# A change to a kernel

A Trainium2 kernel in raw Bass. Each change is traced through the code before it is run; then its result is given, and at the end why.

## The inputs

From the reference program:

~~~python
D_MODEL = 1024
BATCH = 1
SEQ = 512
DEPTH = 2
D_FF = 2816
EPS = 1e-6
FOURIER_GROUPS = 8
FOURIER_GROUP_DIM = 128
FOURIER_WIDTH = FOURIER_GROUPS * FOURIER_GROUP_DIM
DIL_PAIRS = ((128, 1), (512, 4), (2048, 16))
DIL_HEADS_PER_GROUP = 2
DIL_HEAD_DIM = 64
DIL_HEADS = DIL_HEADS_PER_GROUP * len(DIL_PAIRS)
DIL_WIDTH = DIL_HEADS * DIL_HEAD_DIM
DIL_OUT_WIDTH = DIL_HEADS_PER_GROUP * DIL_HEAD_DIM
DIFF_HEADS = 4
DIFF_HEAD_DIM = 64
DIFF_QK_WIDTH = DIFF_HEADS * 2 * DIFF_HEAD_DIM
DIFF_V_DIM = 2 * DIFF_HEAD_DIM
DIFF_V_WIDTH = DIFF_HEADS * DIFF_V_DIM
SUBLN_EPS = 1e-5
Q_BLOCK = 128
IN_WIDTH = FOURIER_WIDTH + 3 * DIL_WIDTH + 2 * DIFF_QK_WIDTH + DIFF_V_WIDTH
N_BRANCHES = 3
NUM_BUCKETS = 32
MAX_DISTANCE = 1024
N_BIAS_HEADS = DIL_HEADS + DIFF_HEADS
NEG_INF = -1e30
DEPTH_2 = 1
MEM_LEN = 256
ATTN_HEADS = 8
ATTN_KV_HEADS = 2
ATTN_HEAD_DIM = 64
ATTN_GROUP = ATTN_HEADS // ATTN_KV_HEADS
WINDOW = 128
ATTN_BLOCK = 128
ROPE_THETA = 10000.0
DN_HEADS = 4
def setup_inputs(seed=0):
    out = dict(first_inputs(seed))
    for name, value in second_inputs(seed + 1).items():
        if name != "x":
            out[name + "_2"] = value
    return out
def setup_inputs(seed=0):
    import zlib
    import numpy as np
    out = dict(_drawn_inputs(seed))
    spreads = {}
    factors = {'b_gate': 7.071,
     'g_dn_out_2': 4.432,
     'attn_sink_2': 8.0,
     'g_mix_post_2': 3.453,
     'g_cross_pre_2': 4.494,
     'g_mem_2': 2.917,
     'g_cross_post_2': 13.168,
     'g_ffn_pre_2': 11.047,
     'g_ffn_post_2': 22.847}
    for name, (base, spread) in spreads.items():
        noise = np.random.default_rng([zlib.crc32(name.encode()), seed]).standard_normal(out[name].shape)
        drawn = base * np.exp(spread * noise) if base else spread * noise
        out[name] = __import__('jax').numpy.asarray(drawn.astype(out[name].dtype))
    for name, factor in factors.items():
        out[name] = (out[name] * factor).astype(out[name].dtype)
    return out
~~~

## The kernel

This version passes the check below. Parts that the changes do not touch are left out, as marked.

~~~python
from contextlib import ExitStack, contextmanager
import numpy as np
import concourse.bass as bass
from concourse import mybir
F32 = mybir.dt.float32
F32R = mybir.dt.float32r
I32 = mybir.dt.int32
ALU = mybir.AluOpType
ACT = mybir.ActivationFunctionType
AX = mybir.AxisListType
ds = bass.ds
P = 128
S = 512
D = 1024
KT = D // P
LAYERS = 2
FF_PARTS = (6, 8, 8)
LANE_JOBS = 454
EPS = 1e-6
def tile(t, k, n=S):
    if isinstance(k, int):
        return t[:, k, 0:n]
    return t[:, ds(k, 1), 0:n].rearrange("p o n -> p (o n)")
class Count:
# ... lines 25 to 29 left out
    def now(self, key):
        value = self.n.get(key, self.first.get(key, 0))
        for reg, per in self.loops:
            if per.get(key, 0):
                value = reg * per[key] + value
        return value
    def up(self, key, by=1):
        self.n[key] = self.n.get(key, self.first.get(key, 0)) + by
        return by
    def next(self, key, by=1):
        self.up(key, by)
        return self.now(key)
    def take(self, key):
        value = self.now(key)
        self.up(key)
        return value
# ... lines 46 to 65 left out
DN_TILES = 12
# ... lines 67 to 157 left out
def ffn_jobs(gate, up, down):
    out, f0 = [], 0
    for n in FF_PARTS:
        cols = slice(f0 * P, (f0 + n) * P)
        pair = np.stack([weight_jobs(gate[:, cols]), weight_jobs(up[:, cols])], 1)
# ... lines 163 to 165 left out
def build(nc, jobs, x_in, small_in, mem_in, pos_in, rel_in, lam_in, dft_in, hot_in, eye_in,
          window_in, chunk_in, swap_in, rows8_in, out):
    NJ = jobs.shape[0]
    with ExitStack() as ctx:
        def sb(name, shape, dt=F32):
            return ctx.enter_context(nc.sbuf_tensor(name, shape, dt))
        def sem(name):
            return ctx.enter_context(nc.semaphore(name))
# ... lines 174 to 179 left out
        m_hi = sb("m_hi", [P, KT, S], F32R)
        m_lo = sb("m_lo", [P, KT, S], F32R)
        T = sb("T", [P, 8, S])
        gr, sg, ur, hf, xsq, acc, std = (T[:, i] for i in range(7))
        rs = sb("rs", [P, S])
        ones = sb("ones", [P, P])
        pt = sb("pt", [P, 30, S])
        tab = sb("tab", [P, BIAS_COLS])
        eye = sb("eye", [P, P])
        stats = sb("stats", [P, 416])
# ... lines 190 to 196 left out
        eps = sb("eps", [P, 3])
        banks = ctx.enter_context(nc.psum_tensor("ps", [P, 8, S], F32))
        ps = [banks[:, i] for i in range(8)]
        x_in_part = [sem(f"x_in_part{i}") for i in range(4)]
        raw_full = [[sem(f"raw_full{i}_half{half}") for half in range(2)] for i in range(2)]
        hi_done = [sem(f"hi_done{i}") for i in range(2)]
        job_half = [sem(f"job_half{i}") for i in range(2)]
        lo_done = [sem(f"lo_done{i}") for i in range(2)]
        job_done = [sem(f"job_done{i}") for i in range(2)]
        evac = [sem(f"evac{i}") for i in range(2)]
        names = """loaded setup_in mixer_in mem_loaded tile_squared par_ready vec_ready vec_stored tab_full
            silu_done h_done m_hi_done m_ready square_done acc_step u_hi_done u_ready stat_done std_done
            dve_step act_step out_done z_full z_act folded middle_full middle_copied pq_full q_copied y_done vt_full vt_done sc_full sc_free
            max_done exp_done prob_done tr_full tr_copied pv_full pv_copied ut_full ut_copied
            rows_full rows_copied mixw_exp mixw_done shares_stored shares_in oT_done total_done
# ... lines 212 to 218 stand in the diff
         max_done, exp_done, prob_done, tr_full, tr_copied, pv_full, pv_copied, ut_full, ut_copied,
         rows_full, rows_copied, mixw_exp, mixw_done, shares_stored, shares_in, oT_done, total_done,
# ... lines 221 to 227 stand in the diff
        FIRST |= {"lo0": 2, "lo1": 2, "rope_done": 2, "dn_copied": 2, "rows_copied": 2, "z_act": 2, "y_done": 2}
        JOB = {f"{k}{s}": 1 for k in ("job", "evac") for s in range(2)}
        PJOB = {**JOB, "lo0": 2, "lo1": 2}
        AJOB = {**JOB, "raw0": 16, "raw1": 16, "slot0": 1, "slot1": 1, "half0": 1, "half1": 1}
        flat = pt[:, :, :].rearrange("p a n -> p (a n)")
        ident = eye[:, 0:P]
        QB, KB, VB, QC, KC, VC = 8, 11, 14, 17, 21, 25
        OC_OF = (18, 19, 20, 16)
        MIX = 12
        MIX_PART = 14
# ... lines 238 to 264 left out
        AQ, AK, AV, DQ, DK, DV, AB, DG, AO = 0, 4, 5, 6, 10, 14, 18, 19, 24
# ... lines 266 to 271 left out
        ktok = tabt[:, 0:4]
        chunk = tabt[:, 4:8].rearrange("p a n -> p (a n)")
        rows8 = pt[0:8, 28:30].rearrange("p a n -> p (a n)")
# ... lines 275 to 278 left out
        gcol = stats[:, 96:128].rearrange("p (c r) -> p c r", c=4)
        bcol = stats[:, 128:160].rearrange("p (c r) -> p c r", c=4)
# ... lines 281 to 283 left out
        LANE = [[T[:, i] for i in range(7)], [pt[:, i] for i in range(6)] + [pt[:, 23]]]
        chunk_terms = (chunk_terms0, chunk_terms1)
        chunk_mm, chunk_dve, chunk_act = (chunk_mm0, chunk_mm1), (chunk_dve0, chunk_dve1), (chunk_act0, chunk_act1)
        turned, turn_copied = (turned0, turned1), (turn_copied0, turn_copied1)
        rows_in, decay_done = (rows_in0, rows_in1), (decay_done0, decay_done1)
        cross_full, own_full, own_done = (cross_full0, cross_full1), (own_full0, own_full1), (own_done0, own_done1)
# ... lines 290 to 295 stand in the diff
        g_rows = pt[0:8, AB]
        STAGES = 17
        TILE_OF = (AK, AQ, AQ + 1, AQ + 2, AQ + 3, AV, DQ, DQ + 1)
# ... lines 299 to 316 left out
        def four(t):
            return t.rearrange("p (h n) -> p h n", h=4)
# ... lines 319 to 323 left out
        def lane_bank(d, name):
            return ps[4 * d + ("level", "b2", "b0", "own").index(name)]
# ... lines 326 to 353 left out
        def _(pool):
# ... lines 355 to 365 left out
            def lane_decays(d, s):
# ... lines 367 to 373 left out
                pool.tensor_tensor(dk, g_row, g[:, :, None].broadcast_to([P, 4, P]), ALU.subtract).then_inc(pool_step, 1)
                pool.wait_ge(pool_step, 2 * s + d + 1)
                pool.tensor_tensor(dk, dk, incl_mask(d)[:, None, :].broadcast_to([P, 4, P]), ALU.add).then_inc(chunk_terms[d], 1)
            def lane_low(s):
                solved = 15 * s - (1 if s else 0)
                if s < 3:
                    for d in range(2):
                        lane_decays(d, s)
                    for d in range(2):
                        pool.wait_ge(decay_done[d], s + 2)
                        pool.tensor_tensor(beta_of[d], beta_of[d], LANE[d][5], ALU.mult).then_inc(weights_ready[d], 1)
                for d in range(2):
                    ch = s if d == 0 else 3 - s
                    cs = slice(ch * P, ch * P + P)
                    pool.wait_ge(chunk_mm[d], solved + 11)
                    pool.tensor_tensor(four(LANE[d][0]), pt[:, DV:DV + 4, cs],
                                       bcol[:, ch, 4 * d:4 * d + 4][:, :, None].broadcast_to([P, 4, P]), ALU.mult).then_inc(values_ready[d], 1)
                for d in range(2 if s < 3 else 0):
                    ch = s if d == 0 else 3 - s
                    cs = slice(ch * P, ch * P + P)
                    pool.wait_ge(chunk_mm[d], solved + 13)
# ... lines 395 to 400 stand in the diff
            if NJ % 2:
                for half in range(2):
# ... lines 403 to 405 left out
        def _(pe):
            c = Count(FIRST)
            for s in range(2):
                pe.sem_inc(job_done[s], 1)
                pe.sem_inc(job_half[s], 1)
            def job(s, hi, lo, ks=range(KT), ready=None, n=S, stat=False):
                pe.wait_ge(evac[s], c.take(f"evac{s}"))
# ... lines 413 to 546 left out
            def v_tiles(g):
                pe.wait_ge(vt_done, c.take("vt_done"))
                for r in range(4):
                    src = flat[:, (VB * S - 64 + r * P):(VB * S + 64 + r * P)] if g == 0 else tokens(r, pt[:, VB + g])
# ... lines 551 to 728 left out
            def window_attention():
# ... lines 730 to 748 left out
                for u in range(16):
# ... lines 750 to 754 left out
                    pe.wait_ge(tr_copied, c.take("tr_copied"))
# ... lines 756 to 762 left out
                    pe.wait_ge(pv_copied, c.take("pv_copied"))
                    for m in range(2):
                        for n, k in enumerate(keys):
                            mm = pe.matmul(ps[5][:, 64 * m:64 * m + 64], T[:, 4 + m, n * P:n * P + P], v[:, k, 64 * m:64 * m + 64],
                                           start=n == 0, stop=n == len(keys) - 1)
# ... lines 768 to 774 stand in the diff
                        pe.wait_ge(pv_copied, c.now("pv_copied"))
# ... lines 776 to 810 stand in the diff
                if h == 0:
                    pe.wait_ge(oT_done, c.now("oT_done") + 4)
                    c.up("oT_done", 4)
                pe.wait_ge(ut_copied, c.take("ut_copied"))
                for r in range(4):
                    mm = pe.transpose(ps[7][:, r * P:r * P + P], pt[:, AO + r, h * P:h * P + P], ident)
                mm.then_inc(ut_full, c.up("ut_full"))
            def new_part(d, m):
# ... lines 819 to 831 left out
                mm.then_inc(chunk_mm[d], c.up(f"mm{d}"))
# ... lines 833 to 843 left out
            def update(d, m):
                xtc, ac, b2 = LANE[d][2][:, 256:512], LANE[d][4][:, 0:256], lane_bank(d, "b2")
# ... lines 846 to 857 left out
                mm.then_inc(chunk_mm[d], c.up(f"mm{d}"))
            def lane_pe(d, step, stage):
                ch = step if d == 0 else 3 - step
                cs = slice(ch * P, ch * P + P)
                nt, sd, xx, xt, a1, dk, st = (four(t) for t in LANE[d])
                level, b0, own, b2 = (four(lane_bank(d, n)[:, :]) for n in ("level", "b0", "own", "b2"))
                def done(mm):
                    mm.then_inc(chunk_mm[d], c.up(f"mm{d}"))
# ... lines 866 to 871 left out
                def turn_next(d):
                    pe.wait_ge(next_ready[d], c.next(f"next{d}"))
                    for h in range(4):
                        mm = pe.transpose(four(lane_bank(d, "level")[:, :])[:, h], four(LANE[d][0])[:, h], ident)
                    mm.then_inc(next_full[d], c.up(f"turn_next{d}"))
                def queries_state(d):
                    at = (step if d == 0 else 3 - step) * P
                    for h in range(4):
# ... lines 880 to 892 stand in the diff
                        ready(2 if m == 1 and step else 1)
                        turn(d, m)
                        if d == 1:
                            for lane in range(2):
                                pe.wait_ge(turn_copied[lane], c.next(f"turn_copied{lane}"))
                                new_part(lane, m)
                    elif half == 0:
                        ready()
                        new_part(d, m)
                        if m == 3 and d == 1 and step:
# ... lines 903 to 908 stand in the diff
                            after = (ch + 1 if d == 0 else ch - 1) * P
                            keys_by(DK, slice(after, after + P))
                    else:
                        ready(2 if d == 0 and m == 2 and step else 1)
# ... lines 913 to 918 stand in the diff
                    for h in range(4):
                        mm = pe.matmul(b0[:, h], xt[:, h], nt[:, h], start=True, stop=True)
# ... lines 921 to 945 left out
            def value_job(k):
                s = k % 2
                for half in range(2):
                    pe.wait_ge(lo_done[s], c.next(f"lo{s}"))
                    w = half_of(half)
                    for t in range(2):
                        tok = slice(t * P, t * P + P)
                        bank = value_bank(t, half)
# ... lines 954 to 959 left out
            def cross():
                ready = (u_ready, c.now("u"))
                c.up("u", 8)
                def scores(h, q2):
                    if q2 == 0:
                        for s in range(2):
                            pe.wait_ge(evac[s], c.now(f"evac{s}"))
                    pe.wait_ge(sc_free, c.take("sc_free"))
                    for q in range(2):
                        qs = slice((2 * q2 + q) * P, (2 * q2 + q) * P + P)
                        for k in range(2):
                            mm = pe.matmul(ps[2][:, q * 256:q * 256 + 256], pt[:, 2 * h + k, qs], pt[:, 8 + 2 * h + k, 0:256],
                                           start=k == 0, stop=k == 1)
                    mm.then_inc(sc_full, c.up("sc_full"))
                scores(0, 0)
                pe.wait_ge(vm_done, 1)
                for h in range(4):
                    for q2 in range(2):
                        if q2:
                            scores(h, 1)
                        if h < 3:
                            job(q2, m_hi, m_lo)
                        else:
                            part_of_job(q2, u_hi, u_lo, range(6), ready)
                        pe.wait_ge(prob_done, c.next("prob"))
                        pe.wait_ge(tr_copied, c.take("tr_copied"))
                        for q in range(2):
                            for t in range(2):
                                mm = pe.transpose(ps[4][:, t * 256 + q * P:t * 256 + q * P + P], T[:, 0, q * 256 + t * P:q * 256 + t * P + P], ident)
                        mm.then_inc(tr_full, c.up("tr_full"))
                    if h < 3:
                        scores(h + 1, 0)
                    pe.wait_ge(tr_copied, c.now("tr_copied"))
                    pe.wait_ge(pv_copied, c.take("pv_copied"))
                    for f in range(2):
                        for t in range(2):
                            mm = pe.matmul(ps[5 + f][:, :], vm(2 * h + f, t), T[:, 2 + t], start=t == 0, stop=t == 1)
                    mm.then_inc(pv_full, c.up("pv_full"))
                for s in range(2):
                    part_of_job(s, u_hi, u_lo, range(6, KT), ready)
# ... lines 1000 to 1013 left out
        def _(act):
# ... lines 1015 to 1019 left out
            def split(s, half):
                if half == 0:
                    act.wait_ge(raw_full[s][0], c.next(f"raw{s}", 16))
                    act.wait_ge(job_half[s], c.take(f"half{s}"))
                else:
                    act.wait_ge(raw_full[s][1], c.now(f"raw{s}"))
                    act.wait_ge(job_done[s], c.take(f"slot{s}"))
                act.activation(w_hi[:, s, half_of(half)], raw[:, s, half_of(half)], ACT.Copy).then_inc(hi_done[s], 1)
            def pump(s):
                split(s, 0)
                split(s, 1)
# ... lines 1031 to 1049 left out
                act.activation(tile(m_hi, k), hf if src is None else src, ACT.Copy).then_inc(m_hi_done, c.up("m_hi"))
# ... lines 1051 to 1121 left out
                act.activation(tile(m_hi, g), T[:, 7 if g % 2 == 0 else 3], ACT.Copy).then_inc(m_hi_done, c.up("m_hi"))
# ... lines 1123 to 1151 left out
            def dense():
                def exps(u):
# ... lines 1154 to 1198 left out
                    act.activation(tile(m_hi, 1 + h), ps[7 - h % 2][:, :], ACT.Copy, scale=subln).then_inc(m_hi_done, c.up("m_hi"))
                    act.sem_inc(ut_copied, c.up("ut_copied"))
# ... lines 1201 to 1249 left out
            def step(ins):
                ins.then_inc(act_step, c.up("act"))
                act.wait_ge(act_step, c.now("act"))
# ... lines 1253 to 1359 left out
            def window_attention():
# ... lines 1361 to 1364 left out
                def exps(u):
# ... lines 1366 to 1373 left out
                def soft_rows():
                    act.wait_ge(row_terms, c.next("terms"))
# ... lines 1376 to 1378 left out
                    act.activation(e, e, ACT.Ln, bias=ones[0:8, 0:1]).then_inc(row_exps, c.up("exps"))
                exps(0)
                exps(1)
                for u in range(16):
# ... lines 1383 to 1385 left out
                    act.activation(T[:, 5, 0:n], ps[6][:, 0:n], ACT.Copy).then_inc(tr_copied, c.up("tr_copied"))
# ... lines 1387 to 1390 left out
                    if 0 < u <= DN_TILES:
                        act.wait_ge(conv_done, c.next("conv_done"))
                        act.activation(pt[:, DQ + u - 1], T[:, 6 + (u - 1) % 2], ACT.Silu).then_inc(conv_silu, c.up("conv"))
                    if u == 13:
                        soft_rows()
                    if u == 14:
                        act.activation(beta_rows, pt[32:40, AB], ACT.Sigmoid).then_inc(row_exps, c.up("exps"))
                        act.wait_ge(row_exps, c.now("exps"))
                        act.dma_start(rows_dram[8:16], beta_rows).then_inc(rows_stored, 16)
# ... lines 1400 to 1435 stand in the diff
                        if stage < 12:
                            ins = act.activation(LANE[d][2][:, 256:512], turn_bank(d, stage // 2), ACT.Copy)
                        else:
                            for rows in CORNERS:
                                ins = act.activation(four(LANE[d][3])[rows, :, rows], four(lane_bank(d, "b0")[:, :])[rows, :, rows], ACT.Copy)
                        ins.then_inc(turn_copied[d], c.up(f"turn_copied{d}"))
                        if stage == 2 and s < 3 and (s or d):
                            if s == 0:
                                act.wait_ge(rows_stored, 32)
                            for lane in range(2):
                                act.wait_ge(next_ready[lane], s + 1)
# ... lines 1447 to 1450 left out
                    elif stage == SOLVE:
                        act.wait_ge(chunk_mm[d], c.next(f"mm{d}", 13))
# ... lines 1453 to 1458 left out
                    if (s == 0 and stage == 0) or (s < 3 and stage == 10):
                        ends = decay_ends[d][(s + (stage > 0)) % 2]
                        act.wait_ge(chunk_terms[d], c.next(f"terms{d}"))
# ... lines 1462 to 1497 left out
            def cross():
                def values_out(h):
                    act.wait_ge(pv_full, c.next("pv_full"))
                    for f in range(2):
                        act.activation(tile(u_hi, 2 * h + f), ps[5 + f][:, :], ACT.Copy).then_inc(u_hi_done, c.up("u_hi"))
                for h in range(4):
                    pump(1)
                    for q2 in range(2):
                        act.wait_ge(max_done, c.next("max"))
                        for q in range(2):
                            ins = act.activation(T[:, 0, q * 256:q * 256 + 256], ps[2][:, q * 256:q * 256 + 256], ACT.Exp, scale=0.0625,
                                                 bias=stats[:, 48 + q:49 + q], accum_out=stats[:, 52 + q:53 + q])
                        ins.then_inc(exp_done, c.up("exp"))
                        if q2 == 0:
                            if h:
                                values_out(h - 1)
                            if h < 3:
                                pump(0)
                                skip(0)
                                skip(1)
                        act.wait_ge(tr_full, c.next("tr_full"))
                        act.activation(T[:, 2:4, q2 * 256:q2 * 256 + 256], ps[4][:, :].rearrange("p (t n) -> p t n", t=2), ACT.Copy).then_inc(tr_copied, c.up("tr_copied"))
                values_out(3)
# ... lines 1521 to 1552 left out
        def _(dve):
# ... lines 1554 to 1567 left out
            def step(ins):
                ins.then_inc(dve_step, c.up("dve"))
                dve.wait_ge(dve_step, c.now("dve"))
# ... lines 1571 to 1713 left out
            def mix_step(i):
                g = (i + 1) // 2
                dst = pt[:, MIX_PART + (g > 0)]
# ... lines 1717 to 1731 left out
                    dve.sem_inc(logits_ready, c.up("logits_ready"))
# ... lines 1733 to 1870 left out
            def second():
# ... lines 1872 to 1908 left out
                for part, n in enumerate(FF_PARTS):
# ... lines 1910 to 1918 left out
                    if part:
                        with c.loop(dve, 4, JOB if part == 1 else {**JOB, "square": 2, "acc": 2}) as i:
                            for s in range(2):
                                dve.wait_ge(job_done[s], c.next(f"job{s}"))
                                dst = tile(pt, i * 2 + s)
# ... lines 1924 to 1951 left out
            def window_attention():
# ... lines 1953 to 1990 left out
                    dve.tensor_scalar(z, z, 0.0, None, ALU.max).then_inc(row_terms, c.up("terms"))
                def sums_of(chunks):
                    for ch in chunks:
                        cs = slice(ch * P, ch * P + P)
# ... lines 1995 to 1998 left out
                def first_rows():
                    dve.wait_ge(row_exps, c.next("exps"))
                    dve.wait_ge(row_terms, c.now("terms"))
# ... lines 2002 to 2004 left out
                def last_rows():
# ... lines 2006 to 2008 left out
                    dve.scalar_tensor_tensor(out=g_rows, in0=back, scalar=small[0:8, FORWARD + 1:FORWARD + 2], in1=ahead,
                                             op0=ALU.mult, op1=ALU.add).then_inc(rows_step, c.up("rows_step"))
                logits(0)
                logits(1)
                for u in range(16):
# ... lines 2014 to 2019 left out
                    if u < DN_TILES:
                        convolution(u)
                    elif u < 15:
# ... lines 2023 to 2032 stand in the diff
                    dve.wait_ge(conv_silu, i - 1)
                tap = lambda t: small[:, CONV + 5 * i + t:CONV + 5 * i + t + 1]
                step(dve.tensor_scalar(dst, src, tap(2), None, ALU.mult))
                for t in (0, 1, 3, 4):
                    to, frm = (slice(2 - t, S), slice(0, S - 2 + t)) if t < 2 else (slice(0, S + 2 - t), slice(t - 2, S))
                    ins = dve.scalar_tensor_tensor(out=dst[:, to], in0=src[:, frm], scalar=tap(t), in1=dst[:, to], op0=ALU.mult, op1=ALU.add)
                    if t < 4:
# ... lines 2040 to 2067 stand in the diff
                dve.wait_ge(tab3_in, 16)
                def output_squares(r):
                    step(dve.tensor_tensor(T[:, 7], pt[:, AO + r], pt[:, AO + r], ALU.mult))
                    step(dve.tensor_reduce(stats[:, 4 * r:4 * r + 4], four(T[:, 7]), AX.X, ALU.add))
                for d, chunk_step, stage in lane_stages():
# ... lines 2073 to 2075 left out
                    if (d, chunk_step) == (1, 3) and stage in (6, 8):
                        for lane in range(2):
                            dve.wait_ge(chunk_dve[lane], c.now(f"cd{lane}"))
                        output_squares(2 if stage == 6 else 1)
                for d in range(2):
# ... lines 2081 to 2091 stand in the diff
                    if r:
                        key_out(r)
                for h in range(4):
                    dve.wait_ge(ut_full, UT_BEFORE + h + 1)
# ... lines 2096 to 2098 left out
                    dve.sem_inc(ut_copied, 1)
# ... lines 2100 to 2128 left out
            def key_out(j):
                dve.wait_ge(job_done[j % 2], c.next(f"job{j % 2}"))
                dve.tensor_copy(pt[:, 8 + j, 0:256], ps[j % 2][:, 0:256]).then_inc(evac[j % 2], c.up(f"evac{j % 2}"))
            def memory_out(j):
                dve.wait_ge(job_done[j % 2], c.next(f"job{j % 2}"))
                dve.tensor_tensor(pt[:, 8 + j, 0:256], ps[j % 2][:, 0:256], rs_mem[:, :], ALU.mult).then_inc(evac[j % 2], c.up(f"evac{j % 2}"))
            def lane_dve(d, s, stage):
                ch = s if d == 0 else 3 - s
                cs = slice(ch * P, ch * P + P)
                nt, sd, xx, xt, a1, dk, st = (four(t) for t in LANE[d])
                level, b0, own, b2 = (four(lane_bank(d, n)[:, :]) for n in ("level", "b0", "own", "b2"))
                per_head = lambda v: v[:, :, None].broadcast_to([P, 4, P])
                def products():
                    dve.wait_ge(chunk_mm[d], c.next(f"mm{d}"))
                def ready(ins):
                    ins.then_inc(chunk_dve[d], c.up(f"cd{d}"))
                first, second = CORNERS[d], CORNERS[1 - d]
# ... lines 2146 to 2155 stand in the diff
                elif stage < SOLVE:
                    m, half = divmod(stage, 2)
                    products()
                    if half == 0:
                        if m < 6:
                            ready(dve.tensor_tensor(LANE[d][4][:, 0:256].rearrange("p (b t n) -> p b t n", b=2, t=2), corner(new_at),
# ... lines 2162 to 2173 left out
                        ready(dve.tensor_scalar(xt[first, :, second], lane_bank(d, "b2")[first, 0:256].rearrange("p (h n) -> p h n", h=4),
                                                -1.0, None, ALU.mult))
# ... lines 2176 to 2200 left out
            def decays(d, s, g_row):
                g, dk = gcol[:, s if d == 0 else 3 - s, 4 * d:4 * d + 4], four(LANE[d][5])
                ends, last = decay_ends[d][s % 2], P - 1 if d == 0 else 0
                dve.wait_ge(chunk_dve[d], c.now(f"cd{d}"))
                dve.tensor_tensor(ends[:, 0:4], g_row[:, :, last], g, ALU.subtract)
                dve.tensor_copy(ends[:, 4:8], g_row[:, :, last])
                for h in range(4):
                    ins = dve.scalar_tensor_tensor(out=dk[:, h], in0=g_row[:, h], scalar=g[:, h:h + 1], in1=incl_mask(d),
                                                   op0=ALU.subtract, op1=ALU.add)
                ins.then_inc(chunk_terms[d], c.up(f"terms{d}"))
# ... lines 2211 to 2234 left out
            def outputs(d, s):
                ch = s if d == 0 else 3 - s
                o, b0, b1 = four(pt[:, AO + ch]), four(lane_bank(d, "b0")[:, :]), four(lane_bank(d, "own")[:, :])
# ... lines 2238 to 2248 left out
            def cross():
                def values_low(h):
                    for f in range(2):
                        dve.wait_ge(u_hi_done, c.next("u_hi"))
                        dve.tensor_tensor(tile(u_lo, 2 * h + f), ps[5 + f][:, :], tile(u_hi, 2 * h + f).bitcast(F32),
                                          ALU.subtract).then_inc(u_ready, c.up("u"))
                    dve.wait_ge(u_ready, c.now("u"))
                    dve.sem_inc(pv_copied, c.up("pv_copied"))
                for h in range(4):
                    for q2 in range(2):
                        dve.wait_ge(sc_full, c.next("sc_full"))
                        top, share = stats[:, 48:50], stats[:, 56:58]
                        step(dve.tensor_reduce(top, ps[2][:, :].rearrange("p (q n) -> p q n", q=2), AX.X, ALU.max, negate=True))
                        dve.tensor_scalar(top, top, 0.0625, None, ALU.mult).then_inc(max_done, c.up("max"))
                        dve.wait_ge(exp_done, c.next("exp"))
                        dve.sem_inc(sc_free, c.up("sc_free"))
                        step(dve.reciprocal(share, stats[:, 52:54]))
                        p = T[:, 0].rearrange("p (q n) -> p q n", q=2)
                        dve.tensor_tensor(p, p, share[:, :, None].broadcast_to([P, 2, 256]), ALU.mult).then_inc(prob_done, c.up("prob"))
                        if q2 == 0 and h:
                            values_low(h - 1)
                        if h < 3:
                            scaled(q2, pt[:, 2 * h + 2 + q2])
                values_low(3)
# ... lines 2273 to 2296 left out
def arrays_of(i):
# ... lines 2298 to 2309 left out
    heads = w[:, :512].reshape(D, 2, 4, 64).transpose(0, 2, 1, 3).reshape(D, 512)
# ... lines 2311 to 2361 left out
~~~

## The check

Each version is built for the chip and then run in the instruction-level simulator with its race detector on. The run must end, and the outputs must be finite and agree with the reference within bounds. A version can fail by a data race, a semaphore race, a deadlock, NaN or inf, wrong values, a read of memory that it has not written, or a refusal by the build. The simulator fills memory that was never written with NaN and refuses most reads of bytes that still belong to an earlier tile.

## Change 1, to the kernel above

~~~diff
--- before.py
+++ after.py
@@ -212,7 +212,7 @@
             x_done tab2_in rope_full rope_done conv_done conv_silu rows_step kq_ready bc_full chunk_mm0 chunk_mm1
             gain_squared gain_rooted angles_ready tables_ready tab3_in row_terms row_exps chunk_terms0 chunk_terms1
             chunk_dve0 chunk_dve1 chunk_act0 chunk_act1 turned0 turned1 turn_copied0 turn_copied1 rows_stored rows_in0 rows_in1
-            decay_done0 decay_done1 cross_full0 cross_full1 own_full0 own_full1 own_done0 own_done1 next_ready0 next_ready1 next_full0 next_full1 query_state0 query_state1 weights_ready0 weights_ready1 values_ready0 values_ready1 keys_ready0 keys_ready1 pool_step dn_full dn_copied vm_done diag_done rs_full inner_loops logits_ready"""
+            decay_done0 decay_done1 cross_full0 cross_full1 own_full0 own_full1 own_done0 own_done1 next_ready0 next_ready1 next_full0 next_full1 query_state0 query_state1 weights_ready0 weights_ready1 values_ready0 values_ready1 keys_ready0 keys_ready1 queries_squared norms_full corners_clear pool_step dn_full dn_copied vm_done diag_done rs_full inner_loops logits_ready"""
         (loaded, setup_in, mixer_in, mem_loaded, tile_squared, par_ready, vec_ready, vec_stored, tab_full,
          silu_done, h_done, m_hi_done, m_ready, square_done, acc_step, u_hi_done, u_ready, stat_done, std_done,
          dve_step, act_step, out_done, z_full, z_act, folded, middle_full, middle_copied, pq_full, q_copied, y_done, vt_full, vt_done, sc_full, sc_free,
@@ -221,7 +221,7 @@
          x_done, tab2_in, rope_full, rope_done, conv_done, conv_silu, rows_step, kq_ready, bc_full, chunk_mm0, chunk_mm1,
          gain_squared, gain_rooted, angles_ready, tables_ready, tab3_in, row_terms, row_exps, chunk_terms0, chunk_terms1,
          chunk_dve0, chunk_dve1, chunk_act0, chunk_act1, turned0, turned1, turn_copied0, turn_copied1, rows_stored, rows_in0, rows_in1,
-         decay_done0, decay_done1, cross_full0, cross_full1, own_full0, own_full1, own_done0, own_done1, next_ready0, next_ready1, next_full0, next_full1, query_state0, query_state1, weights_ready0, weights_ready1, values_ready0, values_ready1, keys_ready0, keys_ready1, pool_step, dn_full, dn_copied, vm_done, diag_done, rs_full, inner_loops, logits_ready) = [sem(n) for n in names.split()]
+         decay_done0, decay_done1, cross_full0, cross_full1, own_full0, own_full1, own_done0, own_done1, next_ready0, next_ready1, next_full0, next_full1, query_state0, query_state1, weights_ready0, weights_ready1, values_ready0, values_ready1, keys_ready0, keys_ready1, queries_squared, norms_full, corners_clear, pool_step, dn_full, dn_copied, vm_done, diag_done, rs_full, inner_loops, logits_ready) = [sem(n) for n in names.split()]
         FIRST = {k + str(i): 1 for k in ("job", "slot", "half", "evac") for i in range(2)}
         FIRST |= {k: 1 for k in ("q_copied", "vt_done", "sc_free", "tr_copied", "pv_copied",
                                  "ut_copied", "oT_done")}
@@ -290,6 +290,8 @@
         next_ready, next_full = (next_ready0, next_ready1), (next_full0, next_full1)
         query_state = (query_state0, query_state1)
         weights_ready, values_ready, keys_ready = (weights_ready0, weights_ready1), (values_ready0, values_ready1), (keys_ready0, keys_ready1)
+        key_sums, key_scales = stats[:, 16:32], stats[:, 48:64]
+        query_scales, query_squares = stats[:, 32:48], stats[:, 64:80]
         g_of, beta_of = [pt[:, 28], pt[:, 29]], [pt[:, AB], T[:, 7]]
         mem_squares = rs[:, :]
         beta_rows = T[0:8, 7]
@@ -395,6 +397,9 @@
                     pool.tensor_tensor(four(LANE[d][4]), ktok[:, :, cs],
                                        decay_ends[d][s % 2][:, 0:4][:, :, None].broadcast_to([P, 4, P]), ALU.mult).then_inc(keys_ready[d], 1)
             jobs_low(0, LANE_JOBS // 2)
+            for d in range(2):
+                pool.wait_ge(chunk_mm[d], 1)
+                pool.memset(LANE[d][3], 0.0).then_inc(corners_clear, 1)
             for s in range(4):
                 lane_low(s)
             jobs_low(LANE_JOBS // 2, NJ // 2)
@@ -768,7 +773,7 @@
                     mm.then_inc(pv_full, c.up("pv_full"))
                 free = c.now("ut_copied")
                 c.up("ut_copied", 4)
-                for f in range(4):
+                def outputs_turned(f):
                     if f != 1:
                         pe.wait_ge(ut_copied, free + max(f - 1, 0))
                     if f == 0:
@@ -776,35 +781,48 @@
                     for r in range(4):
                         mm = pe.transpose(ps[7 - f % 2][:, r * P:r * P + P], pt[:, AO + r, f * P:f * P + P], ident)
                     mm.then_inc(ut_full, c.up("ut_full"))
+                pe.wait_ge(conv_silu, DN_TILES)
+                for pair in range(2):
+                    for i in range(2 * pair, 2 * pair + 2):
+                        turn_tile(2 + i % 2, pt[:, DK + i])
+                    for f in range(2 * pair, 2 * pair + 2):
+                        outputs_turned(f)
+            def turn_tile(bank, src):
+                pe.wait_ge(dn_copied, c.take("dn_copied") - 1)
+                for r in range(4):
+                    mm = pe.transpose(ps[bank][:, r * P:r * P + P], src[:, r * P:r * P + P], ident)
+                mm.then_inc(dn_full, c.up("dn_full"))
             def delta_net():
-                pe.wait_ge(rows_step, c.next("rows_step", 1))
+                pe.wait_ge(rows_step, 1)
                 pe.wait_ge(row_exps, 2)
                 for r in range(4):
-                    pe.transpose(ps[5][:, r * 8:r * 8 + 8], g_rows[:, r * P:r * P + P], ident[0:8, 0:8])
+                    pe.transpose(ps[4][:, r * 8:r * 8 + 8], g_rows[:, r * P:r * P + P], ident[0:8, 0:8])
                 for r in range(4):
-                    mm = pe.transpose(ps[4][:, r * 8:r * 8 + 8], beta_rows[:, r * P:r * P + P], ident[0:8, 0:8])
+                    mm = pe.transpose(ps[4][:, 32 + r * 8:40 + r * 8], beta_rows[:, r * P:r * P + P], ident[0:8, 0:8])
                 mm.then_inc(bc_full, 1)
-                for i in range(8):
-                    pe.wait_ge(conv_silu, c.next("conv"))
-                    pe.wait_ge(dn_copied, c.take("dn_copied") - 1)
+                for h in range(4):
+                    pe.wait_ge(queries_squared, h + 1)
                     for r in range(4):
-                        mm = pe.transpose(ps[2 + i % 2][:, r * P:r * P + P], pt[:, DQ + i, r * P:r * P + P], ident)
-                    mm.then_inc(dn_full, c.up("dn_full"))
+                        mm = pe.matmul(ps[5][:, 4 * r + h:4 * r + h + 1], T[:, h, r * P:r * P + P], ones[:, 0:1], start=True, stop=True)
+                mm.then_inc(norms_full, 1)
+                def cross(d, heads):
+                    cs = slice(0, P) if d == 0 else slice(3 * P, 4 * P)
+                    for h in heads:
+                        row = rows8[:, (4 * d + h) * P:(4 * d + h) * P + P]
+                        pe.matmul(four(lane_bank(d, "b0")[:, :])[:, h], row, g_rows[:, cs], start=True, stop=True)
+                        mm = pe.matmul(four(lane_bank(d, "b2")[:, :])[:, h], row, beta_rows[:, cs], start=True, stop=True)
+                    if heads[-1] == 3:
+                        mm.then_inc(cross_full[d], c.up(f"cross{d}"))
+                pe.wait_ge(evac[1], c.now("evac1"))
+                pe.wait_ge(dn_copied, c.now("dn_copied"))
+                cross(0, range(4))
+                pe.wait_ge(ut_copied, c.now("ut_copied"))
+                pe.wait_ge(row_exps, 4)
                 for i in range(4):
-                    pe.wait_ge(conv_silu, c.next("conv"))
-                    pe.wait_ge(dn_copied, c.take("dn_copied") - 1)
-                    for r in range(4):
-                        mm = pe.transpose(ps[2 + i % 2][:, r * P:r * P + P], pt[:, DV + i, r * P:r * P + P], ident)
-                    mm.then_inc(dn_full, c.up("dn_full"))
-                for i in range(8):
                     pe.wait_ge(kq_ready, c.next("kq"))
-                    pe.wait_ge(dn_copied, c.take("dn_copied") - 1)
-                    src = T[:, i] if i < 4 else ktok[:, i - 4]
-                    for r in range(4):
-                        mm = pe.transpose(ps[2 + i % 2][:, r * P:r * P + P], src[:, r * P:r * P + P], ident)
-                    mm.then_inc(dn_full, c.up("dn_full"))
+                    turn_tile((7, 3)[i % 2], ktok[:, i])
+                    cross(1, (i,))
                 pe.wait_ge(dn_copied, c.now("dn_copied"))
-                pe.wait_ge(rows_step, c.next("rows_step", 1))
                 for d, step, stage in lane_stages():
                     lane_pe(d, step, stage)
             def head_out(h):
@@ -880,13 +898,12 @@
                         mm = pe.matmul(four(lane_bank(d, "own")[:, :])[:, h], pt[:, DQ + h, at:at + P], four(LANE[d][6])[:, h], start=True, stop=True)
                     mm.then_inc(query_state[d], c.up(f"qs{d}"))
                 if stage == 0 and step == 0:
-                    for h in range(4):
-                        pe.matmul(b0[:, h], rows8[:, (4 * d + h) * P:(4 * d + h) * P + P], g_rows[:, cs], start=True, stop=True)
-                        mm = pe.matmul(b2[:, h], rows8[:, (4 * d + h) * P:(4 * d + h) * P + P], beta_rows[:, cs], start=True, stop=True)
-                    mm.then_inc(cross_full[d], c.up(f"cross{d}"))
                     keys_by(DK, cs)
                 elif stage == 1 and step == 0:
                     turn_next(d)
+                    if d == 1:
+                        for i in range(2):
+                            turn_tile((3, 7)[i], pt[:, DV + i])
                 elif 1 < stage < SOLVE:
                     m, half = divmod(stage, 2)
                     if half == 0 and m < 3:
@@ -903,6 +920,8 @@
                             ready()
                         turn(d, m)
                         if m == 3:
+                            if step == 0 and d == 0:
+                                pe.wait_ge(dn_copied, c.now("dn_copied"))
                             keys_by(DQ, cs)
                         elif m == 5 and step < 3:
                             pe.wait_ge(own_done[d], c.next(f"owned{d}"))
@@ -913,6 +932,9 @@
                         if m >= 3:
                             pe.wait_ge(turn_copied[d], c.next(f"turn_copied{d}"))
                         update(d, m)
+                        if (d, step, m) == (1, 0, 1):
+                            for i in range(2, 4):
+                                turn_tile((3, 7)[i % 2], pt[:, DV + i])
                 elif stage == SOLVE:
                     ready()
                     pe.wait_ge(values_ready[d], step + 1)
@@ -1400,36 +1422,45 @@
                     if u < 14:
                         exps(u + 2)
                 c.up("pv_full", 16)
-                for f in range(4):
-                    act.wait_ge(ut_full, c.next("ut_full"))
-                    if f == 0:
-                        act.dma_start(chunk, chunk_in).then_inc(tab3_in, 16)
-                    act.activation(tile(m_hi, f), ps[7 - f % 2][:, :], ACT.Copy).then_inc(m_hi_done, c.up("m_hi"))
+                act.wait_ge(rows_step, 1)
+                for pair in range(2):
+                    for i in range(2 * pair, 2 * pair + 2):
+                        turned_tile(2 + i % 2, ktok[:, i])
+                    for f in range(2 * pair, 2 * pair + 2):
+                        act.wait_ge(ut_full, c.next("ut_full"))
+                        if f == 0:
+                            act.dma_start(chunk, chunk_in).then_inc(tab3_in, 16)
+                        act.activation(tile(m_hi, f), ps[7 - f % 2][:, :], ACT.Copy).then_inc(m_hi_done, c.up("m_hi"))
                 c.up("m", 4)
+            def turned_tile(bank, dst):
+                act.wait_ge(dn_full, c.next("dn_full"))
+                act.activation(dst, ps[bank][:, :], ACT.Copy).then_inc(dn_copied, c.up("dn_copied"))
             def delta_net():
-                def to_tokens(i, dst):
-                    act.wait_ge(dn_full, c.next("dn_full"))
-                    act.activation(dst, ps[2 + i % 2][:, :], ACT.Copy).then_inc(dn_copied, c.up("dn_copied"))
-                act.wait_ge(rows_step, 1)
+                for h in range(4):
+                    act.activation(T[:, h], pt[:, DQ + h], ACT.Square).then_inc(queries_squared, 1)
                 act.dma_start(rows_dram[0:8], g_rows).then_inc(rows_stored, 16)
-                for i in range(DN_TILES):
-                    to_tokens(i, T[:, i] if i < 4 else ktok[:, i - 4] if i < 8 else pt[:, DV + i - 8])
-                for half in range(2):
-                    sums = stats[:, 16 * half:16 * half + 16]
-                    act.wait_ge(row_terms, c.next("terms"))
-                    act.activation(sums, sums, ACT.Sqrt, bias=eps[:, 0:1]).then_inc(row_exps, c.up("exps"))
+                act.wait_ge(row_terms, c.next("terms"))
+                act.activation(key_sums, key_sums, ACT.Sqrt, bias=eps[:, 0:1]).then_inc(row_exps, c.up("exps"))
+                act.wait_ge(norms_full, 1)
+                act.activation(query_scales, ps[5][:, 0:16], ACT.Sqrt, bias=eps[:, 0:1]).then_inc(row_exps, c.up("exps"))
                 act.wait_ge(row_terms, c.next("terms"))
                 act.activation(eg, gcol, ACT.Exp).then_inc(row_exps, c.up("exps"))
-                for i in range(8):
-                    to_tokens(i, pt[:, DQ + i])
-                pump(1)
-                assert c.now("raw0") == c.now("raw1") == 8 * LANE_JOBS
+                for i in range(4):
+                    turned_tile((7, 3)[i % 2], pt[:, DK + i])
                 def load_rows(d, s):
                     after = (s if d == 0 else 3 - s) * P
                     for first, to in ((0, g_of[d]), (8, beta_of[d])):
                         act.dma_start(four(to), bass.AP(rows_dram.tensor, (first + 4 * d) * S + after, [[0, P], [S, 4], [1, P]])).then_inc(rows_in[d], 16)
                 for d, s, stage in lane_stages():
                     input_act(d, s, stage)
+                    if (d, s) == (1, 0) and stage in (1, 3):
+                        for i in range(stage - 1, stage + 1):
+                            turned_tile((3, 7)[i % 2], pt[:, DV + i])
+                    elif (d, s, stage) == (1, 0, 5):
+                        pump(1)
+                        assert c.now("raw0") == c.now("raw1") == 8 * LANE_JOBS
+                    elif (d, s, stage) == (0, 0, 12):
+                        act.wait_ge(corners_clear, 2)
                     memory_act(d, s, stage, (0, 2, 3))
                     if stage < SOLVE and stage > 1 and stage % 2 == 0:
                         act.wait_ge(turned[d], c.next(f"turned{d}"))
@@ -2023,10 +2054,25 @@
                         (row_logits, first_rows, last_rows)[u - DN_TILES]()
                     outputs(u)
                 scaled(1, pt[:, 23])
-                for f in range(4):
+                def lower_turned(f):
                     lower(f, ps[7 - f % 2][:, :])
                     dve.wait_ge(m_ready, c.now("m"))
                     dve.sem_inc(ut_copied, 1)
+                def key_squares(i):
+                    dve.wait_ge(dn_copied, c.next("dn_copied"))
+                    step(dve.tensor_tensor(T[:, 6], ktok[:, i], ktok[:, i], ALU.mult))
+                    step(dve.tensor_reduce(key_sums[:, 4 * i:4 * i + 4], four(T[:, 6]), AX.X, ALU.add))
+                key_squares(0)
+                lower_turned(0)
+                lower_turned(1)
+                for i in range(1, 4):
+                    key_squares(i)
+                dve.sem_inc(row_terms, c.up("terms"))
+                dve.wait_ge(bc_full, 1)
+                dve.tensor_copy(gcol.rearrange("p c r -> p (c r)"), ps[4][:, 0:32]).then_inc(row_terms, c.up("terms"))
+                step(dve.tensor_copy(bcol.rearrange("p c r -> p (c r)"), ps[4][:, 32:64]))
+                lower_turned(2)
+                lower_turned(3)
             def convolution(i):
                 src, dst = pt[:, DQ + i], T[:, 6 + i % 2]
                 if i >= 2:
@@ -2040,28 +2086,16 @@
                         step(ins)
                 ins.then_inc(conv_done, c.up("conv_done"))
             def delta_net():
-                for i in range(8):
-                    dve.wait_ge(dn_copied, c.next("dn_copied"))
-                    t = T[:, i] if i < 4 else ktok[:, i - 4]
-                    sq = T[:, 6]
-                    if i == 0:
-                        dve.wait_ge(conv_silu, 11)
-                    step(dve.tensor_tensor(sq, t, t, ALU.mult))
-                    step(dve.tensor_reduce(stats[:, 4 * i:4 * i + 4], four(sq), AX.X, ALU.add))
-                    if i % 4 == 3:
-                        dve.sem_inc(row_terms, c.up("terms"))
-                c.up("dn_copied", 12)
-                dve.wait_ge(bc_full, 1)
-                dve.tensor_copy(gcol.rearrange("p c r -> p (c r)"), ps[5][:, 0:32]).then_inc(row_terms, c.up("terms"))
-                step(dve.tensor_copy(bcol.rearrange("p c r -> p (c r)"), ps[4][:, 0:32]))
-                for i in range(8):
-                    if i % 4 == 0:
-                        dve.wait_ge(row_exps, c.next("exps"))
-                        step(dve.reciprocal(stats[:, 32 + 4 * i:48 + 4 * i], stats[:, 4 * i:4 * i + 16]))
-                    if i == 0:
-                        step(dve.tensor_scalar(stats[:, 32:48], stats[:, 32:48], float(P ** -0.5), None, ALU.mult))
-                    t = four(T[:, i] if i < 4 else ktok[:, i - 4])
-                    dve.tensor_tensor(t, t, stats[:, 32 + 4 * i:36 + 4 * i, None].broadcast_to([P, 4, P]), ALU.mult).then_inc(kq_ready, c.up("kq"))
+                c.up("dn_copied", 8)
+                dve.wait_ge(row_exps, c.next("exps"))
+                step(dve.reciprocal(key_scales, key_sums))
+                for i in range(4):
+                    t = four(ktok[:, i])
+                    dve.tensor_tensor(t, t, key_scales[:, 4 * i:4 * i + 4, None].broadcast_to([P, 4, P]), ALU.mult).then_inc(kq_ready, c.up("kq"))
+                dve.wait_ge(row_exps, c.next("exps"))
+                step(dve.reciprocal(query_scales, query_scales))
+                step(dve.tensor_scalar(query_scales, query_scales, float(P ** -0.5), None, ALU.mult))
+                step(dve.tensor_tensor(query_squares, query_scales, query_scales, ALU.mult))
                 dve.wait_ge(row_exps, c.next("exps"))
                 dve.tensor_tensor(beg, eg, bcol, ALU.mult).then_inc(rows_step, c.up("rows_step"))
                 dve.wait_ge(rows_step, c.now("rows_step"))
@@ -2081,11 +2115,12 @@
                     dve.wait_ge(chunk_dve[d], c.now(f"cd{d}"))
                 output_squares(0)
                 output_squares(3)
-                dve.sem_inc(row_terms, c.up("terms"))
+                dve.tensor_tensor(stats[:, 0:16], stats[:, 0:16], query_squares, ALU.mult).then_inc(row_terms, c.up("terms"))
                 key_out(0)
                 dve.wait_ge(std_done, c.next("std", 2))
                 dve.wait_ge(row_exps, c.next("exps"))
                 step(dve.reciprocal(stats[:, 16:32], stats[:, 0:16]))
+                step(dve.tensor_tensor(stats[:, 16:32], stats[:, 16:32], query_scales, ALU.mult))
                 for r in range(4):
                     o = four(pt[:, AO + r])
                     dve.tensor_tensor(o, o, stats[:, 16 + 4 * r:20 + 4 * r, None].broadcast_to([P, 4, P]), ALU.mult).then_inc(oT_done, c.up("oT_done"))
@@ -2146,10 +2181,11 @@
                 corner = lambda at: solve_banks[d][:, :, at:at + P].rearrange("p b (t n) -> p b t n", t=2)
                 if stage == 0:
                     if s == 0:
-                        dve.wait_ge(cross_full[d], c.next(f"cross{d}"))
-                        decays(d, 0, b0)
+                        if d == 0:
+                            for lane in range(2):
+                                dve.wait_ge(cross_full[lane], c.next(f"cross{lane}"))
+                                decays(lane, 0, four(lane_bank(lane, "b0")[:, :]))
                         next_matrix(d, b2)
-                        step(dve.memset(LANE[d][3], 0.0))
                 elif stage == 1:
                     if s == 0:
                         first_level(d)
~~~

### Trace

1. Inventory in diff order.
- Names: three semaphores, `queries_squared`, `norms_full`, `corners_clear`, in both lists in the same position.
- Views: `key_sums` 16:32, `query_scales` 32:48, `key_scales` 48:64, `query_squares` 64:80 of `stats`.
- Pool: memset of `LANE[d][3]` (`T[:,3]`, `pt[:,3]`) after `chunk_mm[d] >= 1`.
- PE window tail: key tiles turned through banks 2, 3 between output turns on 7, 6.
- PE `delta_net`: g and beta columns both in bank 4, query norms in bank 5, `cross` hoisted, normalized keys through banks 7, 3, second `rows_step` wait gone.
- PE lanes: value tiles turned at (1,0,1) and (1,0,3), `dn_copied` wait at (0,0,6).
- ACT: matching copies, squares, `pump(1)` moved to (1,0,5), wait on `corners_clear`.
- DVE: key squares in the window tail, both lanes' `decays` at (0,0,0), query scale moved to the output.

2. Does `dn_copied` add up? FIRST gives 2. `turn_tile` waits `take - 1`. Window keys take 2,3,4,5 and wait 1,2,3,4: K2 on bank 2 needs value 3, which is K0 copied. After four, `now` is 6. Normalized keys take 6..9: the third, on bank 7 again, waits 7, the first one's copy. Values take 10..13: V2 on bank 3 waits 11, V0 copied; V3 on bank 7 waits 12, V1 copied. DVE uses 3..6 then `c.up("dn_copied", 8)` gives 14, equal to 2 + 12 copies.

3. Can the window tail deadlock? PE: K0, K1, out0, out1, K2, K3, out2 (free+1), out3 (free+2), then `bc_full`. ACT copies in that order. DVE: `key_squares(0)`, lower 0, lower 1, squares 1..3, `wait bc_full`, lower 2, lower 3. out3 needs only lower 0 and 1, so `bc_full` comes without lower 2. No cycle.

4. Are early writes of `ktok` safe over the table region? ACT first passes `act.wait_ge(rows_step, 1)`, covering DVE's row work, and `dn_full`, which PE posts after its window matmuls. DVE score work precedes the probabilities that PE consumed.

5. `T[:, 6]`: the old `conv_silu, 11` wait is gone. PE now waits `conv_silu, DN_TILES`, then `dn_full`, then ACT's copy, then DVE's `dn_copied`. That chain orders `key_squares` after the last silu read.

6. Banks 4 and 5. DVE reads `ps[4][:, 0:64]` before lower 2. PE waits `ut_copied` at free+4 before touching banks 4, 6 or 7 in the lanes, so that read is over. Bank 5 norms: `pe.wait_ge(pv_copied, c.now("pv_copied"))` at f == 0 precedes. ACT reads `ps[5][:, 0:16]` and raises `row_exps` to 4 (Ln 1, sigmoid 2, keys 3, queries 4); PE waits 4 before `cross(1, ...)` writes bank 5. Completion-attached increments are what the Trainium skill's PSUM page asks for.

7. `cross(0)` writes banks 1 and 2. Bank 1 is closed by `evac[1]`, bank 2 by `dn_copied` at 6. Bank 0 is evacuated by DVE before its later `kq_ready`, which PE waits on.

8. Norm layout. `T[:, h]` is channel-major; the matmul against `ones[:, 0:1]` gives token sums at column 4r+h. Outputs read 4r+h too. Keys: `key_sums[:, 4i + r]` for head i, applied as `key_scales[:, 4i:4i+4]` on four token blocks. Both agree. Each one-column fp32 norm matmul is a whole group of its own (`start=True, stop=True`) in disjoint columns, and no other group is open in bank 5, so clearing `has_written` bits does no harm.

9. Arithmetic of the deferred scale. The lanes are linear in the query, both directions share a token's scale, and squares are multiplied by `query_squares` before the root; the reciprocal is then multiplied by `query_scales`. That equals normalizing first, `eps` included.

10. Removed `rows_step` second wait. It ordered `beg`, `bcol` and the bank reads. `bcol` is a `step` before lower 2, covered by `ut_copied`; `beg` precedes every DVE lane op, whose `chunk_dve` PE needs before `chunk_mm` 11, on which Pool waits. Where `rows8` gets loaded is left out; no printed line ties it to the removed wait.

11. Values. Pool reads `pt[:, DV:DV+4, cs]` after `chunk_mm[d] >= 11`. PE waits all value copies at (0,0,6), when roughly five products are counted, so 11 follows it. Is bank 3 or 7 in use at (1,0,1)? `turn_next` on both lanes has waited `next_ready`, so the step-0 matrices exist. The printed step-0 uses of the own banks other than `keys_by(DK, cs)` at stage 0 come later, after the `dn_copied` wait.

12. Decays. DVE at (0,0,0) waits both `cross_full`. PE posts both before entering the lanes; the keys it needs come from DVE's earlier `kq_ready` and ACT's copies. ACT needs `row_terms` twice, given by `sem_inc` and the `gcol` copy, both before DVE's first new `row_exps` wait. No circle. The `tab3_in` wait stands before the mask read.

13. Corner clear. PE's norm reads of `T[:, 3]` precede its first `chunk_mm[0]`; matmuls complete in order. ACT's first corner write at (0,0,12) waits `corners_clear` 2, and DVE's off-corner write needs the product after `turn_copied`. Pool reaches the memset after `jobs_low`, whose last high part now comes at (1,0,5), before stage 12. Does PE want that job earlier than ACT's stage 5? The memory stages are left out; the assertion after `pump(1)` still demands 16 × 227 = 3632 = 8 × 454 on both slots, so nothing may pump before it.

14. `query_scales` and `query_squares` must survive the lanes. Printed users of 48:58 (`cross`) come later; `gcol` starts at 96. Output squares use 0:16, and 16:32 is rewritten only at the end. Left-out lines could touch 64:80, but none printed does.

15. `load_rows` overwrites `g_rows` and `beta_rows`; at its first use ACT waits `rows_stored` 32 and both `next_ready`, later than the hoisted `cross` reads.

16. Weighing: no fault found. The riskiest new access is the value turn into banks 3 and 7 in mid-lane, closed by `turn_next` before it and `pe.wait_ge(dn_copied, c.now("dn_copied"))` before the query products. Remaining doubt sits in left-out memory stages and `stats` columns. The forecast is a pass.

Verdict before the run: it passes the check (chance of passing: 77 in 100).

### Result

The version passed the check. It also gave the right result on a Trainium2 chip.

## Why change 1 passed

A near version failed with a data race:

~~~text
PsumBankConflict: PSUM bank conflict (core 0): DVE READ(ps) and the earlier PE WRITE(ps) both use PSUM bank 4, partitions 0-31, and nothing orders them: the earlier instruction is PE instruction #11507 and engine DVE is only synchronized with PE instructions through #11491.
Prior Instruction I-4923 :  PE Matmult out=[dt.float32@ps_set+2127:[[4096, 128], [1, 1]]] in=[dt.float32@ones_set:[[128, 128], [1, 1]], dt.float32@T_set+1920:[[4096, 128], [1, 128]]] start_tensor_calc=True stop_tensor_calc=True tile_size=(128, 128) tile_position=(0, 0)  update:S[norms_full]++1
[cut]
~~~

From that version to this one:

~~~diff
--- before.py
+++ after.py
@@ -804,5 +804,5 @@
                     pe.wait_ge(queries_squared, h + 1)
                     for r in range(4):
-                        mm = pe.matmul(ps[4][:, 64 + 4 * r + h:65 + 4 * r + h], T[:, h, r * P:r * P + P], ones[:, 0:1], start=True, stop=True)
+                        mm = pe.matmul(ps[5][:, 4 * r + h:4 * r + h + 1], T[:, h, r * P:r * P + P], ones[:, 0:1], start=True, stop=True)
                 mm.then_inc(norms_full, 1)
                 def cross(d, heads):
@@ -818,4 +818,5 @@
                 cross(0, range(4))
                 pe.wait_ge(ut_copied, c.now("ut_copied"))
+                pe.wait_ge(row_exps, 4)
                 for i in range(4):
                     pe.wait_ge(kq_ready, c.next("kq"))
@@ -1442,5 +1443,5 @@
                 act.activation(key_sums, key_sums, ACT.Sqrt, bias=eps[:, 0:1]).then_inc(row_exps, c.up("exps"))
                 act.wait_ge(norms_full, 1)
-                act.activation(query_scales, ps[4][:, 64:80], ACT.Sqrt, bias=eps[:, 0:1]).then_inc(row_exps, c.up("exps"))
+                act.activation(query_scales, ps[5][:, 0:16], ACT.Sqrt, bias=eps[:, 0:1]).then_inc(row_exps, c.up("exps"))
                 act.wait_ge(row_terms, c.next("terms"))
                 act.activation(eg, gcol, ACT.Exp).then_inc(row_exps, c.up("exps"))
~~~

The norm matmuls run right after `bc_full`, gated only by `queries_squared`. DVE's reads `ps[4][:, 0:32]` and `ps[4][:, 32:64]` wait only for `bc_full`. Nothing orders the two, so they must use different banks. `ps[5][:, 4 * r + h:4 * r + h + 1]` supplies that.

The near version wrote `ps[4][:, 64 + 4 * r + h:65 + 4 * r + h]`. The message's `ps_set+2127` is 4 × 512 + 79, column 79 of bank 4, and `T_set+1920` is h = 3, r = 3: the last norm matmul. DVE was ordered only through #11491, 16 before #11507. That is likely the `bc_full` transpose followed by 16 norms; the DVE side is likely one of the two column copies. The rule, from the message and the Trainium skill's PSUM page: two engines conflict on one bank and quadrant even at disjoint columns.

Bank 5 is lane 1's `b2`, which `cross(1, (i,))` writes. `pe.wait_ge(row_exps, 4)` holds PE until ACT's root of `ps[5][:, 0:16]` is done: Ln 1, sigmoid 2, keys 3, queries 4. The new bank without that wait was not run. Earlier readers of bank 5 are closed by `pe.wait_ge(pv_copied, c.now("pv_copied"))`.

The trace in hindsight. The forecast was right. Step 6 decided it: it closes bank 5 before the norms with `pv_copied` and after them with `row_exps` 4. It does not say that the norms and DVE's bank 4 reads are unordered and safe only because the banks differ. Step 16 ranks the value turn as riskiest; the near version broke at the norm bank instead.

The recounts hold: the first value 2 plus 12 copies gives 14, and 16 × 227 = 8 × 454 = 3632.

Step 11's "roughly five products" is an estimate. Steps 10, 13 and 14 leave doubts on unprinted lines (the load of `rows8`, the memory stages, the `stats` columns); the passing check and the correct chip result show no fault there in these runs.

To carry over. When small matmul results are packed into a PSUM bank, check by bank and quadrant, not by column, that every other engine's read of that bank is ordered with the write. If they move to another bank, find that bank's next writer and the wait that holds it until they have been read.
